# A change to a kernel

A Trainium2 kernel in raw Bass. Each change is traced through the code before it is run; then its result is given, and at the end why.

## The inputs

From the reference program:

~~~python
D_MODEL = 2048
BATCH = 1
SEQ = 256
DEPTH = 1
DEC_BATCH = 8
DEC_SEQ = 4
PAST_LEN = 2048
PAGE_SIZE = 128
N_HEADS = 8
HEAD_DIM = 128
ATTN_WIDTH = N_HEADS * HEAD_DIM
IDX_HEADS = 16
IDX_DIM = 64
TOPK_MAX = 256
CONV_WIDTH = D_MODEL // 2
CONV_K = 3
D_FF = 4 * D_MODEL
N_BUCKETS = 32
MAX_DISTANCE = 128
Q_BLOCK = 64
EPS = 1e-6
SPLITS = (ATTN_WIDTH, ATTN_WIDTH, ATTN_WIDTH,
          IDX_HEADS * IDX_DIM, IDX_DIM, IDX_HEADS,
          CONV_WIDTH, CONV_WIDTH, CONV_WIDTH,
          D_MODEL, D_MODEL)
N_IN = sum(SPLITS)
kernel_name = "hybrid_dsa_shortconv_gated_step"
_drawn_inputs = setup_inputs
def setup_inputs(seed: int = 0) -> dict:
    key = jax.random.key(seed)
    ks = jax.random.split(key, 20)
    n_pages = PAST_LEN // PAGE_SIZE
    n_pool = (DEC_BATCH * n_pages * 5) // 4
    nrm = lambda k, shape, scale: jax.random.normal(k, shape, jnp.float32) * scale
    page_table = jax.random.permutation(ks[0], n_pool)[:DEC_BATCH * n_pages].reshape(DEC_BATCH, n_pages).astype(jnp.int32)
    return {
        "x_prompt": nrm(ks[1], (BATCH, SEQ, D_MODEL), 1.0),
        "x_sample": nrm(ks[2], (DEC_BATCH, DEC_SEQ, D_MODEL), 1.0),
        "cache_k": nrm(ks[3], (DEPTH, n_pool, PAGE_SIZE, N_HEADS, HEAD_DIM), 1.0),
        "cache_v": nrm(ks[4], (DEPTH, n_pool, PAGE_SIZE, N_HEADS, HEAD_DIM), 1.0),
        "cache_kidx": nrm(ks[5], (DEPTH, n_pool, PAGE_SIZE, IDX_DIM), 1.0),
        "state_conv": nrm(ks[6], (DEPTH, DEC_BATCH, CONV_K - 1, CONV_WIDTH), 1.0),
        "page_table": page_table,
        "rel_bias": nrm(ks[7], (N_BUCKETS, N_HEADS), 0.1),
        "norm_mix_g": 1.0 + nrm(ks[8], (DEPTH, D_MODEL), 0.01),
        "w_in": nrm(ks[9], (DEPTH, D_MODEL, N_IN), D_MODEL ** -0.5),
        "conv_w": nrm(ks[10], (DEPTH, CONV_K, CONV_WIDTH), CONV_K ** -0.5),
        "w_pa": nrm(ks[11], (DEPTH, ATTN_WIDTH, D_MODEL), ATTN_WIDTH ** -0.5),
        "w_pb": nrm(ks[12], (DEPTH, CONV_WIDTH, D_MODEL), CONV_WIDTH ** -0.5),
        "w_o": nrm(ks[13], (DEPTH, D_MODEL, D_MODEL), D_MODEL ** -0.5),
        "norm_mlp_g": 1.0 + nrm(ks[14], (DEPTH, D_MODEL), 0.01),
        "w_mlp_in": nrm(ks[15], (DEPTH, D_MODEL, D_FF), D_MODEL ** -0.5),
        "w_mlp_out": nrm(ks[16], (DEPTH, D_FF, D_MODEL), D_FF ** -0.5),
        "norm_final_g": 1.0 + nrm(ks[17], (D_MODEL,), 0.01),
    }
def setup_inputs(seed=0):
    import zlib
    import numpy as np
    out = dict(_drawn_inputs(seed))
    spreads = {}
    factors = {'rel_bias': 42.596,
     'norm_mix_g': 3.937,
     'norm_mlp_g': 37.381,
     'norm_final_g': 31.854,
     'cache_k': 4.249,
     'cache_v': 4.803,
     'cache_kidx': 4.708}
    for name, (base, spread) in spreads.items():
        noise = np.random.default_rng([zlib.crc32(name.encode()), seed]).standard_normal(out[name].shape)
        drawn = base * np.exp(spread * noise) if base else spread * noise
        out[name] = __import__('jax').numpy.asarray(drawn.astype(out[name].dtype))
    for name, factor in factors.items():
        out[name] = (out[name] * factor).astype(out[name].dtype)
    return out
~~~

## The kernel

This version passes the check below. Parts that the changes do not touch are left out, as marked.

~~~python
from contextlib import ExitStack
import concourse.bass as bass
from concourse import mybir
ALU = mybir.AluOpType
ACT = mybir.ActivationFunctionType
F32 = mybir.dt.float32
I32 = mybir.dt.int32
F32R = mybir.dt.float32r
U32 = mybir.dt.uint32
AX_X = mybir.AxisListType.X
P = 128
D = 2048
KT = D // P
SEQ = 256
DB, DT = 8, 4
NS = DB * DT
TOK = SEQ + NS
H, HD = 8, 128
AW = H * HD
IH, ID = 16, 64
CW = 1024
CT = CW // P
DFF = 4 * D
PAST, PS = 2048, 128
NPG = PAST // PS
POOL = DB * NPG * 5 // 4
TOPK = 256
TOPP = 64
NB = 32
UNITS = TOPK // 4
NEG = -3.0e38
MARK = -3.3e38
CUT = -3.2e38
OFF = -1.0e30
EPS = 1e-6
QKS = float(HD) ** -0.5
BUCKET_LO = list(range(17)) + [19, 21, 24, 27, 31, 35, 40, 46, 52, 59, 67, 77, 87, 99, 113]
CK = 8
CN = 256
RING = 4
TW = 384
Q0, K0, V0, QI0, KI0 = 0, AW, 2 * AW, 3 * AW, 4 * AW
WI0 = KI0 + ID
CX0 = WI0 + IH
CB0, CC0, GA0 = CX0 + CW, CX0 + 2 * CW, CX0 + 3 * CW
GB0 = GA0 + D
NIN = GB0 + D
CONST_P = [("ident", P), ("rs", 4 * P), ("rall", P), ("rnew", P), ("s32", NS), ("b4", P), ("ok4", 4),
           ("iota", NPG), ("tpos", 1), ("nd", DT)]
CONST_E = [("onehot", TW), ("amask", DB * P), ("causal", 3 * P), ("pgsel", P), ("r8", 1)]
def offsets(layout):
    at, out = 0, {}
    for name, n in layout:
        out[name] = (at, n)
        at += n
    return out, at
CP, CPW = offsets(CONST_P)
CE, CEW = offsets(CONST_E)
class Chain:
    def __init__(self, eng, sem):
        self.eng, self.sem, self.n, self.base = eng, sem, 0, None
    def __call__(self, ins):
        ins.then_inc(self.sem, 1)
        self.n += 1
        self.eng.wait_ge(self.sem, self.n if self.base is None else self.base + self.n)
    def enter(self, t, per):
        self.base, self.per, self.n0 = t * per, per, self.n
    def leave(self, times):
        assert self.n - self.n0 == self.per, (self.n - self.n0, self.per)
        self.n = self.n0 + self.per * times
        self.base = None
def build(nc, I, O):
    with ExitStack() as ctx:
        place = {}
        top = [-(-nc.sbuf_base // 64) * 64]
        def sb(name, shape, dt=F32, at=None):
            n = 4
            for d in shape[1:]:
                n *= d
            if at is None:
                at, top[0] = top[0], top[0] + -(-n // 32) * 32
            place[name] = at
            return nc.alloc_sbuf_tensor_at(name, shape, dt, offset=at)
        def view(t, a, shape, parts=P):
            n = 1
            for s in shape:
                n *= s
            v = t[0:parts, a:a + n]
            if len(shape) == 1:
                return v
            names = "abcd"[:len(shape)]
            return v.rearrange(f"p ({' '.join(names)}) -> p {' '.join(names)}", **dict(zip(names, shape)))
        wring = sb("wring", [P, RING, CK, CN])
        xT = sb("xT", [P, KT, TOK])
        hA = sb("hA", [P, KT, TOK])
        zB = sb("zB", [P, KT, TOK])
        G = sb("G", [P, 2 * KT * TOK])
# ... lines 98 to 105 left out
        lg = sb("lg", [P, UNITS + 1, H])
# ... lines 107 to 116 left out
        small = sb("small", [P, 64])
# ... lines 118 to 136 left out
        XH, XL = sb("XH", [P, KT, TOK], F32R, at=place["qT"]), sb("XL", [P, KT, TOK], F32R, at=place["uv"])
        YH, YL = sb("YH", [P, KT, TOK], F32R, at=place["hA"]), sb("YL", [P, KT, TOK], F32R, at=place["G"] + 4 * KT * TOK)
        WH = sb("WH", [P, 2, CK, CN], F32R, at=place["wring"] + 2 * 4 * CK * CN)
        WL = sb("WL", [P, 2, CK, CN], F32R, at=place["uv"] + 4 * KT * TOK)
        assert place["uv"] + 4 * KT * TOK + 4 * 2 * CK * CN <= place["vnrep"] + 4 * AW
        def flat(t):
            return t[:].rearrange("p a b -> p (a b)")
        zf, kvf, qf, kf = flat(zB), flat(kv), flat(qT), flat(kT)
# ... lines 145 to 154 left out
        GA, GB = view(G, 0, [KT, TOK]), view(G, KT * TOK, [KT, TOK])
# ... lines 156 to 180 left out
        smx, smt = lps[0][0:H, 0:P], lps[0][0:H, P:P + NS]
        def const(name, rows=P):
            where, t = (CP, cp) if name in CP else (CE, ce)
            a, n = where[name]
            return t[0:rows, a:a + n]
        PM = ctx.enter_context(nc.psum_tensor("PM", [P, 8, 512], F32))
        S = {n: ctx.enter_context(nc.semaphore(n)) for n in (
# ... lines 188 to 195 left out
            "unit_read conv_done tmax_ready tmax_turned tmax_wide tmax_back lg_shifted lg_exp lsum_ready lsum_wide "
            "sp_ready unit_summed o_copied ot_done ot_copied "
            "ul_ready ul_turned ul_copied u_out res_add relu_raw relu_done y_turned y_copied y_out "
            "ptT_in ptT_ready prow_sum prow_ready wh_ready wl_ready xh_ready xl_ready yh_ready yl_ready mix_sum dve_step").split()}
        ld = [ctx.enter_context(nc.semaphore(f"weights_in{i}")) for i in range(RING)]
        ks = [ctx.enter_context(nc.semaphore(f"rows_in{i}")) for i in range(4)]
        pages_in = [ctx.enter_context(nc.semaphore(f"pages_in{i}")) for i in range(DB)]
        tabs = [ctx.enter_context(nc.semaphore(f"table_out{i}")) for i in range(4)]
        scratch = nc.dram_tensor("bias_scratch", [H, P * (TW + 1)], F32, kind="Internal").ap()
        wv = {n: I[n].rearrange("(k p) n -> p k n", p=P) for n in ("w_in", "w_pa", "w_pb", "w_o", "w_mlp_in", "w_mlp_out")}
        SEGS = [QI0, Q0, K0, V0, CX0, CC0, CB0]
        NPAIR = 4 * len(SEGS) + 16
        C_MIX = 2 * NPAIR
        C_WO = C_MIX + 16
        C_MLP = C_WO + 16
        block = ctx.enter_context(nc.Block())
        @block.sync
        def _(eng):
            w = wv["w_in"]
            def half(a, i):
                return a[:, CK * (i % 2):CK * (i % 2) + CK]
            def turn(chunks, used):
                for i, (src, col) in enumerate(chunks):
                    if used is not None:
                        eng.wait_ge(S["chunk_used"], used + i)
                    eng.dma_start(wring[:, i], src[:, :, bass.ds(col, CN)]).then_inc(ld[i], 16)
            def win(col, t):
                return [(half(w, i), t * (2 * CN) + (col + CN * (i // 2))) for i in range(4)]
            eng.dma_start(wk, w[:, :, KI0:KI0 + ID + IH]).then_inc(S["wk_in"], 16)
            turn(win(QI0, 0), None)
            turn(win(QI0, 1), 1)
            for s, col in enumerate(SEGS[1:]):
                with eng.Fori(0, 2) as t:
                    turn(win(col, t), t * 4 + (8 * (s + 1) - RING + 1))
            with eng.Fori(0, 8) as t:
                turn(win(GA0, t), t * 4 + (8 * len(SEGS) - RING + 1))
            def turn2(chunks, split):
                for i, (src, col) in enumerate(chunks):
                    if split is None and i < 2:
                        eng.wait_ge(S["chunk_used"], C_MIX - 3 + i)
                    elif split is None:
                        eng.wait_ge(S["wl_ready"], i - 1)
                    else:
                        eng.wait_ge(S["wl_ready"], split + i)
                    eng.dma_start(wring[:, i % 2], src[:, :, bass.ds(col, CN)]).then_inc(ld[i % 2], 16)
            def mix_chunks(t):
                return [(wv["w_pa" if i % 2 else "w_pb"], t * (2 * CN) + CN * (i // 2)) for i in range(4)]
            turn2(mix_chunks(0), None)
            with eng.Fori(1, 4) as t:
                turn2(mix_chunks(t), t * 4 - 1)
            with eng.Fori(0, 4) as t:
                turn2([(half(wv["w_o"], i), t * (2 * CN) + CN * (i // 2)) for i in range(4)], t * 4 + (C_WO - C_MIX - 1))
# ... lines 248 to 261 left out
        def _(pe):
            def bank(i, a=0, n=512, rows=P, r0=0):
                return PM[r0:r0 + rows, i, a:a + n]
            def transpose(out, in_):
                n = in_.shape[0]
                return pe.transpose(out, in_, cp[0:n, 0:n])
            def product(slot, count, b0, rhs, k0, first, last):
                pe.wait_ge(ld[slot], count)
                for o in range(2):
                    for k in range(CK):
                        m = pe.matmul(bank(b0 + o, 0, TOK), wring[:, slot, k, o * P:o * P + P], rhs[:, k0 + k, :],
                                      start=(first and k == 0), stop=(last and k == CK - 1))
                m.then_inc(S["chunk_used"], 1)
            def win_half(p, half):
                if half == 0 and p >= 2:
                    pe.wait_ge(S["win_evac"], p - 1)
                product((2 * p + half) % 4, 16 * ((2 * p + half) // 4 + 1), 2 * (p % 2), hA, CK * half, half == 0, half == 1)
            def win_turns(p0, times, between=None):
                with pe.Fori(0, times) as t:
                    for i in range(4):
                        if i % 2 == 0:
                            pe.wait_ge(S["win_evac"], t * 2 + (p0 + i // 2 - 1))
                        product(i, t * 16 + 16 * (p0 // 2 + 1), 2 * (i // 2), hA, CK * (i % 2), i % 2 == 0, i % 2 == 1)
                        if between:
                            between(t, i)
            def product3(i, split, b0, rhs, k0, first, last):
                pe.wait_ge(S["wl_ready"], split)
                rh, rl_ = rhs
                for o in range(2):
                    for k in range(CK):
                        wh, wl = (w[:, i % 2, k, o * P:o * P + P] for w in (WH, WL))
                        out = bank(b0 + o, 0, TOK)
                        pe.matmul(out, wh, rh[:, k0 + k, :], start=(first and k == 0), stop=False)
                        pe.matmul(out, wh, rl_[:, k0 + k, :], start=False, stop=False)
                        m = pe.matmul(out, wl, rh[:, k0 + k, :], start=False, stop=(last and k == CK - 1))
                m.then_inc(S["chunk_used"], 1)
            def wide(base, rhs, done, n0, before, m0):
                def turn(t, first):
                    for i in range(4):
                        if first:
                            pe.wait_ge(before, m0 - 1 if i == 0 else m0)
                        elif i % 2 == 0:
                            pe.wait_ge(done, t * 2 + (n0 + i // 2 - 1))
                        product3(i, t * 4 + (base - C_MIX + i + 1), 2 * (i // 2), rhs, CK * (i % 2), i % 2 == 0, i % 2 == 1)
                turn(0, True)
                with pe.Fori(1, 4) as t:
                    turn(t, False)
            def sum_squares(n, b):
                for k in range(KT):
                    pe.wait_ge(S["sq_ready"], KT * n + k + 1)
                    m = pe.matmul(bank(b, 0, TOK), ones[:], (sq if n else hA)[:, k, :], start=(k == 0), stop=(k == KT - 1))
                m.then_inc(S["sumsq"], 1)
# ... lines 314 to 371 left out
            def turn_keys(b):
                pe.wait_ge(pages_in[b], 16)
                for c in range(2):
                    at = 2 * b + c
                    if at >= 3:
                        pe.wait_ge(S["kp_copied"], at - 2)
                    for g in range(4):
                        m = transpose(bank(4 + at % 3, g * P, P), rawk[b][:, 4 * c + g, :])
                    m.then_inc(S["kp_turned"], 1)
            def scores(b, c):
                at = 3 * b + c
                if at >= 2:
                    pe.wait_ge(S["sscore_relu"], at - 1)
                if c < 2:
                    pe.wait_ge(S["kp_copied"], 2 * b + 2)
                for e in range(2 if c < 2 else 1):
                    r = ID * e
                    rhs = kiP[r:r + ID, b % 2, 512 * c:512 * c + 512] if c < 2 else kiT[0:ID, SEQ + DT * b:SEQ + DT * b + DT]
                    m = pe.matmul(PM[r:r + ID, at % 2, 0:rhs.shape[1]], qs2[r:r + ID, b].rearrange("p h t -> p (h t)"), rhs,
                                  start=True, stop=True)
                m.then_inc(S["sscore_done"], 1)
            def combine(b, c):
                at = 3 * b + c
                pe.wait_ge(S["sscore_relu"], at + 1)
                if c < 2:
                    m = pe.matmul(bank(2 + c, 0, 512, 2 * NS), Wc[:, b, :], rl[:, at % 2, :], start=(b == 0), stop=(b == DB - 1))
                else:
                    m = pe.matmul(bank(7, 0, DT, NS), Wc[0:ID, b, 0:NS], rl[0:ID, at % 2, 0:DT], start=(b == 0), stop=(b == DB - 1))
                m.then_inc(S["scomb_done"], 1)
# ... lines 401 to 414 left out
            def next_bank():
                if nat[0] >= 4:
                    pe.wait_ge(S["nat_copied"], nat[0] - 3)
                nat[0] += 1
                return 4 + (nat[0] - 1) % 4
# ... lines 420 to 455 left out
            def prompt_logits(h):
                if h:
                    pe.wait_ge(S["plog_read"], h)
                pe.matmul(bank(4, 0, P), qT[:, h, 0:P], kT[:, h, 0:P], start=True, stop=True)
                pe.matmul(bank(4, P, SEQ), qT[:, h, P:SEQ], kT[:, h, 0:SEQ], start=True, stop=True).then_inc(S["plog_done"], 1)
            def prompt_turn(h):
                pe.wait_ge(S["pprob_ready"], h + 1)
                if h:
                    pe.wait_ge(S["pt_copied"], h)
                for i in range(3):
                    m = transpose(bank(5, i * P, P), lps[h % 2][:, i * P:i * P + P])
                m.then_inc(S["pt_turned"], 1)
            def prompt_out(h):
                pe.wait_ge(S["pt_copied"], h + 1)
                if h:
                    pe.wait_ge(S["po_copied"], h)
                pe.matmul(bank(6, 0, SEQ), Vp[:, 0, h * HD:h * HD + HD], pT[:, 0:SEQ], start=True, stop=False)
                pe.matmul(bank(6, P, P), Vp[:, 1, h * HD:h * HD + HD], pT[:, SEQ:3 * P], start=False, stop=True).then_inc(S["po_done"], 1)
# ... lines 474 to 480 left out
                    prompt_out(j - 1)
            prompt_turn(H - 1)
            prompt_out(H - 1)
            win_turns(28, 4)
            pe.wait_ge(S["ul_ready"], 1)
            pe.wait_ge(S["po_copied"], H)
            for half in range(2):
                for i in range(4):
                    m = transpose(bank(5 + half, i * P, P, 18), ulast[:, 4 * half + i, :])
                m.then_inc(S["ul_turned"], 1)
            pe.wait_ge(S["tmax_ready"], 1)
            transpose(bank(4, 0, P, H), small[:, 0:H]).then_inc(S["tmax_turned"], 1)
            pe.wait_ge(S["tmax_wide"], 1)
            transpose(bank(7, 0, H), smx).then_inc(S["tmax_back"], 1)
            pe.wait_ge(S["lsum_ready"], 1)
            pe.matmul(bank(4, 0, H), const("b4"), small[:, 16:16 + H], start=True, stop=True).then_inc(S["lsum_wide"], 1)
            pe.wait_ge(S["ul_copied"], 2)
            def unit_sum(ring, rows, first=False):
                for h in range(H):
                    m = pe.matmul(PM[0:NS, 6 + h // 4, (h % 4) * HD:(h % 4) * HD + HD], sp[:, ring, h, :], rows[:, h * HD:h * HD + HD],
                                  start=(first and h % 4 == 0), stop=False, skip_group_check=True)
                m.then_inc(S["unit_summed"], 1)
            def v_units(t, i):
                for r in range(4):
                    pe.wait_ge(S["sp_ready"], t * 16 + (4 * i + r + 2))
                    pe.wait_ge(ks[r], t * 64 + 16 * (UNITS // 4 + i + 1))
                    unit_sum((1 + r) % 2, kv[:, r, :])
# ... lines 508 to 516 left out
            def mix_turn(t, first):
                for i in range(4):
                    if first and i < 2:
                        pe.wait_ge(S["xl_ready"], i + 1)
                    elif not first and i % 2 == 0:
                        pe.wait_ge(S["yl_ready"], t * 2 + (i // 2 - 1))
                    product3(i, t * 4 + (i + 1), 4 * (i // 2) + 2 * (i % 2), (XH, XL), CT * (i % 2), True, True)
# ... lines 524 to 544 left out
        def _(act):
            def bank(i, a=0, n=512, rows=P, r0=0):
                return PM[r0:r0 + rows, i, a:a + n]
            def copy(out, in_, **kw):
                return act.activation(out, in_, ACT.Copy, **kw)
# ... lines 550 to 562 left out
            def squares(n, wait):
                for k in range(KT):
                    if wait:
                        act.wait_ge(S["x_copied"], k + 1)
                    act.activation((sq if n else hA)[:, k, :], xT[:, k, :], ACT.Square).then_inc(S["sq_ready"], 1)
            def root(n, b):
                act.wait_ge(S["sumsq"], n + 1)
                if n:
                    act.wait_ge(S["h_ready"], KT * n)
                act.activation(rinv[:], bank(b, 0, TOK), ACT.Sqrt, bias=eps[:, 0:1], scale=1.0 / D).then_inc(S["rms_ready"], 1)
            squares(0, True)
            act.wait_ge(S["gains_turned"], 1)
            copy(gcol[:], bank(0, 0, 3 * KT + 3 * CT)).then_inc(S["gains_copied"], 1)
            act.wait_ge(S["consts_set"], 2)
            root(0, 1)
            for h in range(H):
                act.wait_ge(S["tab_done"], h + 1)
                if h >= 4:
                    act.wait_ge(tabs[h % 4], 16)
                copy(table[:, h % 4, :], bank(6 + h % 2, 0, TW)).then_inc(S["tab_copied"], 1)
                act.wait_ge(S["tab_copied"], h + 1)
                act.dma_start(scratch[h].rearrange("(p w) -> p w", w=TW + 1)[:, 0:TW], table[:, h % 4, :]).then_inc(tabs[h % 4], 16)
# ... lines 585 to 598 left out
            act.wait_ge(S["wc_turned"], 1)
            copy(Wc.rearrange("p a b -> p (a b)"), bank(5, 0, 2 * DB * NS)).then_inc(S["wc_copied"], 1)
            def evac(p, out, func=ACT.Copy):
                act.wait_ge(S["chunk_used"], 2 * p + 2)
                act.activation(out, PM[:, 2 * (p % 2):2 * (p % 2) + 2, 0:TOK], func).then_inc(S["win_evac"], 1)
            for p in range(4):
                evac(p, qiT[:, 2 * p:2 * p + 2, :])
            act.wait_ge(S["win_evac"], 4)
            act.dma_start(qswap[0:ID], qiT[ID:P, :, SEQ:TOK]).then_inc(S["qs_moved"], 16)
            act.dma_start(qswap[ID:P], qiT[0:ID, :, SEQ:TOK]).then_inc(S["qs_moved"], 16)
# ... lines 609 to 638 left out
            def nat(n, out, in_):
                act.wait_ge(S["nat_done"], n + 1)
                copy(out, in_).then_inc(S["nat_copied"], 1)
# ... lines 642 to 663 left out
            def prompt_turned(h):
                act.wait_ge(S["pt_turned"], h + 1)
                if h:
                    act.wait_ge(S["po_done"], h)
                copy(pT[:], bank(5, 0, 3 * P)).then_inc(S["pt_copied"], 1)
            def prompt_copied(h):
                act.wait_ge(S["po_done"], h + 1)
                copy(zB[:, h, 0:SEQ], bank(6, 0, SEQ)).then_inc(S["po_copied"], 1)
# ... lines 672 to 682 left out
                    prompt_copied(j - 1)
            prompt_turned(H - 1)
            prompt_copied(H - 1)
            act.wait_ge(S["conv_done"], 1)
            for p in range(28, 36):
                evac(p, GA[:, 2 * (p - 28):2 * (p - 28) + 2, :], ACT.Sigmoid)
            for half in range(2):
                act.wait_ge(S["ul_turned"], half + 1)
                if half == 0:
                    act.wait_ge(S["tmax_ready"], 1)
                copy(uN[:, 512 * half:512 * half + 512], bank(5 + half, rows=18)).then_inc(S["ul_copied"], 1)
            act.wait_ge(S["ul_copied"], 2)
            act.dma_start(O["conv_prompt"], uN[0:2, :]).then_inc(S["u_out"], 16)
            act.dma_start(O["conv_sample"], uN[2:18, :]).then_inc(S["u_out"], 16)
            act.wait_ge(S["lg_shifted"], 1)
            act.activation(lg[:], lg[:], ACT.Exp).then_inc(S["lg_exp"], 1)
            act.activation(XH[:, 0:CT, :], zB[:, CT:KT, :], ACT.Copy).then_inc(S["xh_ready"], 1)
            for p in range(36, 44):
                evac(p, GB[:, 2 * (p - 36):2 * (p - 36) + 2, :], ACT.Sigmoid)
            def high(c):
                n = c - C_MIX
                act.wait_ge(ld[n % 2], 16 * (C_MIX // 4 + n // 2 + 1))
                act.wait_ge(S["chunk_used"], c - 1)
                copy(WH[:, n % 2], wring[:, n % 2]).then_inc(S["wh_ready"], 1)
            def high_pair(c):
                if c < C_MLP + 32 * (DFF // D):
                    high(c)
                    high(c + 1)
# ... lines 711 to 748 left out
        def _(dve):
            step = Chain(dve, S["dve_step"])
            def bank(i, a=0, n=512, rows=P, r0=0):
                return PM[r0:r0 + rows, i, a:a + n]
# ... lines 753 to 755 left out
            dve.tensor_copy(ptTf[:], ptT[:]).then_inc(S["ptT_ready"], 1)
# ... lines 757 to 762 left out
            def normalise(n):
                dve.wait_ge(S["rms_ready"], n + 1)
                step(dve.tensor_scalar(var, bank(1 if n == 0 else 4, 0, TOK), -0.5 / D, -0.5 * EPS, ALU.mult, ALU.add))
                step(dve.reciprocal(rinv[:], rinv[:]))
                step(dve.tensor_tensor(var, var, rinv[:], ALU.mult))
                step(dve.tensor_tensor(var, var, rinv[:], ALU.mult))
                step(dve.scalar_tensor_tensor(out=rinv[:], in0=var, scalar=1.5, in1=rinv[:], op0=ALU.add, op1=ALU.mult))
                if n == 0:
                    dve.wait_ge(S["gains_copied"], 1)
                for k in range(KT):
                    dve.scalar_tensor_tensor(out=(hN if n else hA)[:, k, :], in0=xT[:, k, :], scalar=gcol[:, KT * n + k:KT * n + k + 1],
                                             in1=rinv[:], op0=ALU.mult, op1=ALU.mult).then_inc(S["h_ready"], 1)
            dve.wait_ge(S["x_copied"], KT)
            normalise(0)
            dve.wait_ge(S["h_ready"], KT)
            step(dve.memset(mask2[:], 0.0))
            dve.wait_ge(S["early_in"], 16)
            dve.wait_ge(S["kiwi_copied"], 3)
            for j in range(DB):
                m = dve.tensor_tensor(Amat[:, j, :].rearrange("p (b h t) -> p b h t", b=2, h=IH),
# ... lines 783 to 908 left out
            step(dve.scalar_tensor_tensor(out=lg[:, UNITS, :], in0=kcol, scalar=QKS, in1=lg[:, UNITS, :], op0=ALU.mult, op1=ALU.add))
            byh = lg[:].rearrange("p u h -> p h u")
            dve.tensor_reduce(small[:, 0:H], byh, AX_X, ALU.max).then_inc(S["tmax_ready"], 1)
            dve.wait_ge(S["win_evac"], 28)
            dve.wait_ge(S["pads_zero"], 1)
            cx = zB[:, CT:KT, :]
            step(dve.tensor_tensor(up[:, :, 2:SEQ + 2], cx[:, :, 0:SEQ], ccT[:, :, 0:SEQ], ALU.mult))
# ... lines 916 to 919 left out
            dve.tensor_copy(ulast[:, :, 0:2], up[:, :, SEQ:SEQ + 2])
            dve.tensor_copy(ulast[:, :, 2:18].rearrange("p i (b j) -> p i b j", j=2), us[:, :, :, 4:6]).then_inc(S["ul_ready"], 1)
            for i in range(CT):
                for j in range(3):
                    tap = gcol[:, 3 * KT + CT * j + i:3 * KT + CT * j + i + 1]
                    pp, ps_ = cx[:, i, 0:SEQ], cx[:, i, SEQ:TOK].rearrange("p (b t) -> p b t", b=DB)
                    if j == 0:
# ... lines 927 to 931 left out
            dve.tensor_tensor(cx, cx, cbT, ALU.mult).then_inc(S["conv_done"], 1)
            dve.wait_ge(S["tmax_turned"], 1)
            step(dve.tensor_reduce(smt, bank(4, 0, P, H).rearrange("p (n s) -> p n s", s=4), AX_X, ALU.max))
            dve.tensor_copy(smx.rearrange("p (n s) -> p n s", s=4), smt.unsqueeze(2).to_broadcast([H, NS, 4])).then_inc(S["tmax_wide"], 1)
            dve.wait_ge(S["tmax_back"], 1)
            dve.tensor_tensor(lg[:], lg[:], bank(7, 0, H).unsqueeze(1).to_broadcast([P, UNITS + 1, H]), ALU.subtract).then_inc(S["lg_shifted"], 1)
            dve.wait_ge(S["lg_exp"], 1)
            dve.tensor_reduce(small[:, 16:16 + H], byh, AX_X, ALU.add).then_inc(S["lsum_ready"], 1)
            dve.wait_ge(S["lsum_wide"], 1)
            step(dve.reciprocal(small[:, 32:32 + H], bank(4, 0, H)))
            step(dve.tensor_tensor(lg[:], lg[:], small[:, 32:32 + H].unsqueeze(1).to_broadcast([P, UNITS + 1, H]), ALU.mult))
            def spread(ring, col):
                dve.tensor_tensor(sp[:, ring], const("s32").unsqueeze(1).to_broadcast([P, H, NS]), col, ALU.mult).then_inc(S["sp_ready"], 1)
            dve.wait_ge(S["ul_turned"], 2)
            spread(0, lg[:, UNITS, :].unsqueeze(2).to_broadcast([P, H, NS]))
            dve.wait_ge(S["xh_ready"], 1)
            dve.tensor_tensor(XL[:, 0:CT, :], zB[:, CT:KT, :], XH[:, 0:CT, :], ALU.subtract).then_inc(S["xl_ready"], 1)
            def spread_turn(t, first):
                for r in range(4):
                    if not (first and r == 0):
                        dve.wait_ge(S["unit_summed"], t * 4 + r)
                    spread((1 + r) % 2, lg[:, bass.ds(t * 4 + r, 1), :].rearrange("p a h -> p (a h)").unsqueeze(2).to_broadcast([P, H, NS]))
            spread_turn(0, True)
            with dve.Fori(1, UNITS // 4) as t:
                spread_turn(t, False)
            def low(i, n):
                dve.wait_ge(S["wh_ready"], n)
                dve.tensor_tensor(WL[:, i % 2], wring[:, i % 2], WH[:, i % 2], ALU.subtract).then_inc(S["wl_ready"], 1)
            dve.wait_ge(S["ot_done"], 1)
            dve.wait_ge(S["u_out"], 32)
# ... lines 962 to 964 left out
            dve.tensor_tensor(XL[:, CT:KT, :], zB[:, 0:H, :], XH[:, CT:KT, :], ALU.subtract).then_inc(S["xl_ready"], 1)
# ... lines 966 to 975 left out
                    dve.tensor_tensor(ga, ga, gb, ALU.add).then_inc(S["mix_sum"], 1)
                    dve.wait_ge(S["yh_ready"], t * 2 + (n + 1))
                    yh, yl = (g[:, bass.ds(t * 4 + 2 * n, 2), :] for g in (YH, YL))
                    dve.tensor_tensor(yl, ga, yh, ALU.subtract).then_inc(S["yl_ready"], 1)
                step.leave(4)
            def residual(base, last=False):
                def pair(t, i, ahead=True):
                    if ahead:
                        for j in range(2):
                            low(j, t * 4 + (base - C_MIX + 2 * i + j + 3))
                    dve.wait_ge(S["chunk_used"], t * 4 + (base + 2 * i + 2))
                    x2 = xT[:, bass.ds(t * 4 + 2 * i, 2), :]
                    dve.tensor_tensor(x2, x2, PM[:, 2 * i:2 * i + 2, 0:TOK], ALU.add).then_inc(S["res_add"], 1)
                with dve.Fori(0, 3 if last else 4) as t:
                    for i in range(2):
                        pair(t, i)
                if last:
                    pair(3, 0)
                    pair(3, 1, False)
            residual(C_WO)
            dve.wait_ge(S["res_add"], 8)
            normalise(1)
            for k in range(0, KT, 2):
                dve.wait_ge(S["xh_ready"], 2 + k // 2 + 1)
                dve.tensor_tensor(XL[:, k:k + 2, :], hN[:, k:k + 2, :], XH[:, k:k + 2, :], ALU.subtract).then_inc(S["xl_ready"], 1)
            for f in range(DFF // D):
# ... lines 1002 to 1010 left out
                        dve.tensor_tensor(yl, tr[:, i], yh, ALU.subtract).then_inc(S["yl_ready"], 1)
# ... lines 1012 to 1022 left out
        def _(pool):
            pool.wait_ge(S["prow_ready"], 1)
            for b in range(DB):
                pool.indirect_dma_start(out=rawk[b].rearrange("p a b -> p (a b)"), out_offset=None, in_=I["cache_kidx"],
                                        in_offset=bass.IndirectOffsetOnAxis(ap=prow[:, b:b + 1], axis=0)).then_inc(pages_in[b], 16)
            pool.wait_ge(S["nat_done"], 14)
            pool.memset(up[:, :, 0:2], 0.0).then_inc(S["pads_zero"], 1)
            pool.wait_ge(S["spread_read"], 1)
            pool.wait_ge(S["nat_copied"], 21)
            pool.wait_ge(S["kv_out"], 32)
            for n in range(2 * UNITS):
                src, u = ("cache_k", n) if n < UNITS else ("cache_v", n - UNITS)
                if 4 <= n < UNITS + 4:
                    pool.wait_ge(S["unit_read"], n - 3)
                elif n >= UNITS + 4:
                    pool.wait_ge(S["unit_summed"], u - 2)
                pool.indirect_dma_start(out=kv[:, n % 4, :], out_offset=None, in_=I[src],
                                        in_offset=bass.IndirectOffsetOnAxis(ap=offs[:, u:u + 1], axis=0)).then_inc(ks[n % 4], 16)
def constants():
    import numpy as np
    f = np.float32
    p, n32 = np.arange(P), np.arange(NS)
    c = {}
    c["ident"] = np.eye(P)
    rs = np.zeros((P, 4, P))
    for s in range(4):
        rs[:NS, s] = (p[None, :] == 4 * n32[:, None] + s)
    c["rs"] = rs.reshape(P, -1)
    c["rall"] = rs.sum(1)
    rnew = np.zeros((P, P))
    rnew[:NS] = (n32[:, None] // 4 == p[None, :] // 16) & (n32[:, None] % 4 == p[None, :] % 4)
    c["rnew"] = rnew
    c["s32"] = (p[:, None] // 4 == n32[None, :])
    c["b4"] = (p[:, None] // 4 == p[None, :] // 4)
    ok = np.zeros((P, 4))
    ok[:NS] = np.arange(4)[None, :] <= (n32 % 4)[:, None]
    c["ok4"] = ok
    c["iota"] = np.broadcast_to(np.arange(NPG), (P, NPG))
    c["tpos"] = (PAST + (p // 4) % 4)[:, None]
    c["nd"] = (np.maximum((p // 4) % 4 - p % 4, 0)[:, None] == np.arange(DT)[None, :])
    far = np.maximum(SEQ - 1 - np.arange(TW), 0)
    lo = np.array(BUCKET_LO)
    bucket = (far[None, :] >= lo[:, None]).sum(0) - 1
    oh = np.zeros((P, TW))
    oh[:NB] = bucket[None, :] == np.arange(NB)[:, None]
    c["onehot"] = oh
    am = np.zeros((P, DB, 2, IH, DT))
    for e in range(2):
        for b in range(DB):
            for t in range(DT):
                am[NS * e + DT * b + t, b, e, :, t] = 1
    c["amask"] = am.reshape(P, -1)
    pg = np.zeros((P, P))
    pg[:NPG] = np.arange(NPG)[:, None] == p[None, :] // 8
    c["pgsel"] = pg
    c["r8"] = (p % 8)[:, None]
    k = np.arange(SEQ)
    c["causal"] = np.concatenate([p[:, None] >= p[None, :], P + p[:, None] >= k[None, :]], 1)
    pack = lambda lay: np.ascontiguousarray(np.concatenate([np.asarray(c[n], f) for n, _ in lay], 1))
    return pack(CONST_P), pack(CONST_E)
_SHAPES = {"x_prompt": (SEQ, D), "x_sample": (NS, D), "cache_k": (POOL * PS, AW), "cache_v": (POOL * PS, AW),
# ... lines 1084 to 1086 left out
_OUTS = [("y_prompt", (SEQ, D), (1, SEQ, D)), ("y_sample", (NS, D), (DB, DT, D)),
# ... lines 1088 to 1091 left out
def kernel(**inputs):
# ... lines 1093 to 1100 left out
    for name, a in arrays.items():
        I[name] = nc.dram_tensor(name, a.shape, mybir.dt.from_np(a.dtype), kind="ExternalInput").ap()
    O = {name: nc.dram_tensor("out_" + name, shape, F32, kind="ExternalOutput").ap() for name, shape, _ in _OUTS}
# ... lines 1104 to 1107 left out
~~~

## The check

Each version is built for the chip and then run in the instruction-level simulator with its race detector on. The run must end, and the outputs must be finite and agree with the reference within bounds. A version can fail by a data race, a semaphore race, a deadlock, NaN or inf, wrong values, a read of memory that it has not written, or a refusal by the build. The simulator fills memory that was never written with NaN and refuses most reads of bytes that still belong to an earlier tile.

## Change 1, to the kernel above

~~~diff
--- before.py
+++ after.py
@@ -138,6 +138,10 @@
         YH, YL = sb("YH", [P, KT, TOK], F32R, at=place["hA"]), sb("YL", [P, KT, TOK], F32R, at=place["G"] + 4 * KT * TOK)
         WH = sb("WH", [P, 2, CK, CN], F32R, at=place["wring"] + 2 * 4 * CK * CN)
         WL = sb("WL", [P, 2, CK, CN], F32R, at=place["uv"] + 4 * KT * TOK)
+        raw = [wring[:, i // 2, CK // 2 * (i % 2):CK // 2 * (i % 2) + CK // 2, :] for i in range(4)]
+        VH = sb("VH", [P, 4, 2, CN], F32R, at=place["wring"] + 2 * 4 * CK * CN)
+        VL = sb("VL", [P, 4, 2, CN], F32R, at=place["wring"] + 3 * 4 * CK * CN)
+        hH, hL = sb("hH", [P, KT, TOK], F32R, at=place["xT"]), sb("hL", [P, KT, TOK], F32R, at=place["hA"])
         assert place["uv"] + 4 * KT * TOK + 4 * 2 * CK * CN <= place["vnrep"] + 4 * AW
         def flat(t):
             return t[:].rearrange("p a b -> p (a b)")
@@ -196,16 +200,19 @@
             "unit_read conv_done tmax_ready tmax_turned tmax_wide tmax_back lg_shifted lg_exp lsum_ready lsum_wide "
             "sp_ready unit_summed o_copied ot_done ot_copied "
             "ul_ready ul_turned ul_copied u_out res_add relu_raw relu_done y_turned y_copied y_out "
-            "ptT_in ptT_ready prow_sum prow_ready wh_ready wl_ready xh_ready xl_ready yh_ready yl_ready mix_sum dve_step").split()}
+            "ptT_in ptT_ready prow_sum prow_ready wh_ready wl_ready xh_ready xl_ready yh_ready yl_ready mix_sum dve_step "
+            "x_saved x_back hh_ready hl_ready vh_ready vl_ready").split()}
         ld = [ctx.enter_context(nc.semaphore(f"weights_in{i}")) for i in range(RING)]
         ks = [ctx.enter_context(nc.semaphore(f"rows_in{i}")) for i in range(4)]
         pages_in = [ctx.enter_context(nc.semaphore(f"pages_in{i}")) for i in range(DB)]
         tabs = [ctx.enter_context(nc.semaphore(f"table_out{i}")) for i in range(4)]
+        x_store = nc.dram_tensor("x_store", [P, KT * TOK], F32, kind="Internal").ap()
         scratch = nc.dram_tensor("bias_scratch", [H, P * (TW + 1)], F32, kind="Internal").ap()
         wv = {n: I[n].rearrange("(k p) n -> p k n", p=P) for n in ("w_in", "w_pa", "w_pb", "w_o", "w_mlp_in", "w_mlp_out")}
         SEGS = [QI0, Q0, K0, V0, CX0, CC0, CB0]
         NPAIR = 4 * len(SEGS) + 16
-        C_MIX = 2 * NPAIR
+        UNIT = 8
+        C_MIX = UNIT * NPAIR
         C_WO = C_MIX + 16
         C_MLP = C_WO + 16
         block = ctx.enter_context(nc.Block())
@@ -214,25 +221,27 @@
             w = wv["w_in"]
             def half(a, i):
                 return a[:, CK * (i % 2):CK * (i % 2) + CK]
-            def turn(chunks, used):
-                for i, (src, col) in enumerate(chunks):
-                    if used is not None:
-                        eng.wait_ge(S["chunk_used"], used + i)
-                    eng.dma_start(wring[:, i], src[:, :, bass.ds(col, CN)]).then_inc(ld[i], 16)
-            def win(col, t):
-                return [(half(w, i), t * (2 * CN) + (col + CN * (i // 2))) for i in range(4)]
+            def win(col, p, t=None):
+                for i in range(4):
+                    if t is not None:
+                        eng.wait_ge(S["vl_ready"], t * UNIT + (UNIT * p + 2 * i - 6))
+                    elif p:
+                        eng.wait_ge(S["vl_ready"], UNIT * p + 2 * i - 6)
+                    c = slice(col, col + CN) if t is None else bass.ds(t * CN + col, CN)
+                    eng.dma_start(raw[i], w[:, CK // 2 * i:CK // 2 * i + CK // 2, c]).then_inc(ld[i], 16)
             eng.dma_start(wk, w[:, :, KI0:KI0 + ID + IH]).then_inc(S["wk_in"], 16)
-            turn(win(QI0, 0), None)
-            turn(win(QI0, 1), 1)
+            win(QI0, 0)
+            with eng.Fori(1, 4) as t:
+                win(QI0, 0, t)
             for s, col in enumerate(SEGS[1:]):
-                with eng.Fori(0, 2) as t:
-                    turn(win(col, t), t * 4 + (8 * (s + 1) - RING + 1))
-            with eng.Fori(0, 8) as t:
-                turn(win(GA0, t), t * 4 + (8 * len(SEGS) - RING + 1))
+                with eng.Fori(0, 4) as t:
+                    win(col, 4 * (s + 1), t)
+            with eng.Fori(0, 16) as t:
+                win(GA0, 4 * len(SEGS), t)
             def turn2(chunks, split):
                 for i, (src, col) in enumerate(chunks):
                     if split is None and i < 2:
-                        eng.wait_ge(S["chunk_used"], C_MIX - 3 + i)
+                        eng.wait_ge(S["vl_ready"], C_MIX - 4 + 2 * i + 2)
                     elif split is None:
                         eng.wait_ge(S["wl_ready"], i - 1)
                     else:
@@ -241,6 +250,8 @@
             def mix_chunks(t):
                 return [(wv["w_pa" if i % 2 else "w_pb"], t * (2 * CN) + CN * (i // 2)) for i in range(4)]
             turn2(mix_chunks(0), None)
+            eng.wait_ge(S["chunk_used"], C_MIX)
+            eng.dma_start(xT[:].rearrange("p k n -> p (k n)"), x_store).then_inc(S["x_back"], 16)
             with eng.Fori(1, 4) as t:
                 turn2(mix_chunks(t), t * 4 - 1)
             with eng.Fori(0, 4) as t:
@@ -265,23 +276,28 @@
             def transpose(out, in_):
                 n = in_.shape[0]
                 return pe.transpose(out, in_, cp[0:n, 0:n])
-            def product(slot, count, b0, rhs, k0, first, last):
-                pe.wait_ge(ld[slot], count)
-                for o in range(2):
-                    for k in range(CK):
-                        m = pe.matmul(bank(b0 + o, 0, TOK), wring[:, slot, k, o * P:o * P + P], rhs[:, k0 + k, :],
-                                      start=(first and k == 0), stop=(last and k == CK - 1))
-                m.then_inc(S["chunk_used"], 1)
-            def win_half(p, half):
-                if half == 0 and p >= 2:
-                    pe.wait_ge(S["win_evac"], p - 1)
-                product((2 * p + half) % 4, 16 * ((2 * p + half) // 4 + 1), 2 * (p % 2), hA, CK * half, half == 0, half == 1)
+            def win_half(p, half, t=None):
+                def at(scale, n):
+                    return n if t is None else t * scale + n
+                if half == 0 and (p >= 2 or t is not None):
+                    pe.wait_ge(S["win_evac"], at(2, p - 1))
+                for j in range(4):
+                    pe.wait_ge(S["vl_ready"], at(2 * UNIT, UNIT * p + 4 * half + j + 1))
+                    if p == 0 and t is None:
+                        pe.wait_ge(S["hl_ready"], CK * half + 2 * j + 2)
+                    for o in range(2):
+                        out = bank(2 * (p % 2) + o, 0, TOK)
+                        for n in range(2):
+                            k = CK * half + 2 * j + n
+                            vh, vl = (v[:, j, n, o * P:o * P + P] for v in (VH, VL))
+                            pe.matmul(out, vh, hH[:, k, :], start=(k == 0), stop=False)
+                            pe.matmul(out, vh, hL[:, k, :], start=False, stop=False)
+                            m = pe.matmul(out, vl, hH[:, k, :], start=False, stop=(k == KT - 1))
+                    m.then_inc(S["chunk_used"], 1)
             def win_turns(p0, times, between=None):
                 with pe.Fori(0, times) as t:
                     for i in range(4):
-                        if i % 2 == 0:
-                            pe.wait_ge(S["win_evac"], t * 2 + (p0 + i // 2 - 1))
-                        product(i, t * 16 + 16 * (p0 // 2 + 1), 2 * (i // 2), hA, CK * (i % 2), i % 2 == 0, i % 2 == 1)
+                        win_half(p0 + i // 2, i % 2, t)
                         if between:
                             between(t, i)
             def product3(i, split, b0, rhs, k0, first, last):
@@ -481,19 +497,26 @@
                     prompt_out(j - 1)
             prompt_turn(H - 1)
             prompt_out(H - 1)
-            win_turns(28, 4)
+            def pairs(p0):
+                for p in (p0, p0 + 1):
+                    win_half(p, 0)
+                    win_half(p, 1)
+            pairs(28)
+            pe.wait_ge(S["tmax_ready"], 1)
+            transpose(bank(4, 0, P, H), small[:, 0:H]).then_inc(S["tmax_turned"], 1)
+            pairs(30)
+            pe.wait_ge(S["tmax_wide"], 1)
+            transpose(bank(7, 0, H), smx).then_inc(S["tmax_back"], 1)
             pe.wait_ge(S["ul_ready"], 1)
             pe.wait_ge(S["po_copied"], H)
             for half in range(2):
                 for i in range(4):
                     m = transpose(bank(5 + half, i * P, P, 18), ulast[:, 4 * half + i, :])
                 m.then_inc(S["ul_turned"], 1)
-            pe.wait_ge(S["tmax_ready"], 1)
-            transpose(bank(4, 0, P, H), small[:, 0:H]).then_inc(S["tmax_turned"], 1)
-            pe.wait_ge(S["tmax_wide"], 1)
-            transpose(bank(7, 0, H), smx).then_inc(S["tmax_back"], 1)
+            pairs(32)
             pe.wait_ge(S["lsum_ready"], 1)
             pe.matmul(bank(4, 0, H), const("b4"), small[:, 16:16 + H], start=True, stop=True).then_inc(S["lsum_wide"], 1)
+            pairs(34)
             pe.wait_ge(S["ul_copied"], 2)
             def unit_sum(ring, rows, first=False):
                 for h in range(H):
@@ -574,7 +597,21 @@
             act.wait_ge(S["gains_turned"], 1)
             copy(gcol[:], bank(0, 0, 3 * KT + 3 * CT)).then_inc(S["gains_copied"], 1)
             act.wait_ge(S["consts_set"], 2)
+            act.dma_start(x_store, xT[:].rearrange("p k n -> p (k n)")).then_inc(S["x_saved"], 16)
             root(0, 1)
+            split = [0]
+            def highs(end):
+                for u in range(split[0], min(end, C_MIX)):
+                    act.wait_ge(ld[u // 2 % 4], 16 * (u // 8 + 1))
+                    if u >= 4:
+                        act.wait_ge(S["chunk_used"], u - 3)
+                    copy(VH[:, u % 4], raw[u // 2 % 4][:, 2 * (u % 2):2 * (u % 2) + 2, :]).then_inc(S["vh_ready"], 1)
+                split[0] = max(split[0], min(end, C_MIX))
+            act.wait_ge(S["x_saved"], 16)
+            for k in range(KT):
+                act.wait_ge(S["h_ready"], k + 1)
+                copy(hH[:, k, :], hA[:, k, :]).then_inc(S["hh_ready"], 1)
+            highs(4)
             for h in range(H):
                 act.wait_ge(S["tab_done"], h + 1)
                 if h >= 4:
@@ -599,7 +636,8 @@
             act.wait_ge(S["wc_turned"], 1)
             copy(Wc.rearrange("p a b -> p (a b)"), bank(5, 0, 2 * DB * NS)).then_inc(S["wc_copied"], 1)
             def evac(p, out, func=ACT.Copy):
-                act.wait_ge(S["chunk_used"], 2 * p + 2)
+                highs(UNIT * p + 12)
+                act.wait_ge(S["chunk_used"], UNIT * p + UNIT)
                 act.activation(out, PM[:, 2 * (p % 2):2 * (p % 2) + 2, 0:TOK], func).then_inc(S["win_evac"], 1)
             for p in range(4):
                 evac(p, qiT[:, 2 * p:2 * p + 2, :])
@@ -683,9 +721,13 @@
                     prompt_copied(j - 1)
             prompt_turned(H - 1)
             prompt_copied(H - 1)
+            def gate(p):
+                g = GA if p < 36 else GB
+                evac(p, g[:, 2 * (p % 36 % 28):2 * (p % 36 % 28) + 2, :], ACT.Sigmoid)
+            highs(UNIT * 30 + 4)
             act.wait_ge(S["conv_done"], 1)
-            for p in range(28, 36):
-                evac(p, GA[:, 2 * (p - 28):2 * (p - 28) + 2, :], ACT.Sigmoid)
+            for p in range(28, 32):
+                gate(p)
             for half in range(2):
                 act.wait_ge(S["ul_turned"], half + 1)
                 if half == 0:
@@ -696,9 +738,11 @@
             act.dma_start(O["conv_sample"], uN[2:18, :]).then_inc(S["u_out"], 16)
             act.wait_ge(S["lg_shifted"], 1)
             act.activation(lg[:], lg[:], ACT.Exp).then_inc(S["lg_exp"], 1)
+            for p in range(32, 36):
+                gate(p)
             act.activation(XH[:, 0:CT, :], zB[:, CT:KT, :], ACT.Copy).then_inc(S["xh_ready"], 1)
             for p in range(36, 44):
-                evac(p, GB[:, 2 * (p - 36):2 * (p - 36) + 2, :], ACT.Sigmoid)
+                gate(p)
             def high(c):
                 n = c - C_MIX
                 act.wait_ge(ld[n % 2], 16 * (C_MIX // 4 + n // 2 + 1))
@@ -776,6 +820,10 @@
             normalise(0)
             dve.wait_ge(S["h_ready"], KT)
             step(dve.memset(mask2[:], 0.0))
+            dve.wait_ge(S["kiwi_done"], 1)
+            for k in range(KT):
+                dve.wait_ge(S["hh_ready"], k + 1)
+                dve.tensor_tensor(hL[:, k, :], hA[:, k, :], hH[:, k, :], ALU.subtract).then_inc(S["hl_ready"], 1)
             dve.wait_ge(S["early_in"], 16)
             dve.wait_ge(S["kiwi_copied"], 3)
             for j in range(DB):
@@ -909,6 +957,16 @@
             step(dve.scalar_tensor_tensor(out=lg[:, UNITS, :], in0=kcol, scalar=QKS, in1=lg[:, UNITS, :], op0=ALU.mult, op1=ALU.add))
             byh = lg[:].rearrange("p u h -> p h u")
             dve.tensor_reduce(small[:, 0:H], byh, AX_X, ALU.max).then_inc(S["tmax_ready"], 1)
+            def unit_low(u, t=None):
+                dve.wait_ge(S["vh_ready"], u + 1 if t is None else t * 8 + (u + 1))
+                r = raw[u // 2 % 4][:, 2 * (u % 2):2 * (u % 2) + 2, :]
+                dve.tensor_tensor(VL[:, u % 4], r, VH[:, u % 4], ALU.subtract).then_inc(S["vl_ready"], 1)
+            def unit_lows(first, end):
+                for u in range(first, end):
+                    unit_low(u)
+            U0 = UNIT * 28
+            dve.wait_ge(S["vl_ready"], U0)
+            unit_lows(U0, U0 + 4)
             dve.wait_ge(S["win_evac"], 28)
             dve.wait_ge(S["pads_zero"], 1)
             cx = zB[:, CT:KT, :]
@@ -920,6 +978,7 @@
             dve.tensor_copy(ulast[:, :, 0:2], up[:, :, SEQ:SEQ + 2])
             dve.tensor_copy(ulast[:, :, 2:18].rearrange("p i (b j) -> p i b j", j=2), us[:, :, :, 4:6]).then_inc(S["ul_ready"], 1)
             for i in range(CT):
+                unit_lows(U0 + 4 + 2 * i, U0 + 6 + 2 * i)
                 for j in range(3):
                     tap = gcol[:, 3 * KT + CT * j + i:3 * KT + CT * j + i + 1]
                     pp, ps_ = cx[:, i, 0:SEQ], cx[:, i, SEQ:TOK].rearrange("p (b t) -> p b t", b=DB)
@@ -933,27 +992,37 @@
             dve.wait_ge(S["tmax_turned"], 1)
             step(dve.tensor_reduce(smt, bank(4, 0, P, H).rearrange("p (n s) -> p n s", s=4), AX_X, ALU.max))
             dve.tensor_copy(smx.rearrange("p (n s) -> p n s", s=4), smt.unsqueeze(2).to_broadcast([H, NS, 4])).then_inc(S["tmax_wide"], 1)
+            unit_lows(U0 + 20, U0 + 36)
             dve.wait_ge(S["tmax_back"], 1)
             dve.tensor_tensor(lg[:], lg[:], bank(7, 0, H).unsqueeze(1).to_broadcast([P, UNITS + 1, H]), ALU.subtract).then_inc(S["lg_shifted"], 1)
+            unit_lows(U0 + 36, U0 + 40)
             dve.wait_ge(S["lg_exp"], 1)
             dve.tensor_reduce(small[:, 16:16 + H], byh, AX_X, ALU.add).then_inc(S["lsum_ready"], 1)
+            unit_lows(U0 + 40, U0 + 52)
             dve.wait_ge(S["lsum_wide"], 1)
             step(dve.reciprocal(small[:, 32:32 + H], bank(4, 0, H)))
             step(dve.tensor_tensor(lg[:], lg[:], small[:, 32:32 + H].unsqueeze(1).to_broadcast([P, UNITS + 1, H]), ALU.mult))
             def spread(ring, col):
                 dve.tensor_tensor(sp[:, ring], const("s32").unsqueeze(1).to_broadcast([P, H, NS]), col, ALU.mult).then_inc(S["sp_ready"], 1)
+            unit_lows(U0 + 52, U0 + 60)
             dve.wait_ge(S["ul_turned"], 2)
             spread(0, lg[:, UNITS, :].unsqueeze(2).to_broadcast([P, H, NS]))
+            unit_lows(U0 + 60, U0 + 68)
             dve.wait_ge(S["xh_ready"], 1)
             dve.tensor_tensor(XL[:, 0:CT, :], zB[:, CT:KT, :], XH[:, 0:CT, :], ALU.subtract).then_inc(S["xl_ready"], 1)
-            def spread_turn(t, first):
-                for r in range(4):
-                    if not (first and r == 0):
-                        dve.wait_ge(S["unit_summed"], t * 4 + r)
-                    spread((1 + r) % 2, lg[:, bass.ds(t * 4 + r, 1), :].rearrange("p a h -> p (a h)").unsqueeze(2).to_broadcast([P, H, NS]))
-            spread_turn(0, True)
-            with dve.Fori(1, UNITS // 4) as t:
-                spread_turn(t, False)
+            def spread_turn(n, t=None):
+                for v in range(4 * n, 4 * n + 4):
+                    at = v if t is None else t * 8 + v
+                    if v < UNITS - 4:
+                        unit_low(U0 + 68 + v, t)
+                    if v or t is not None:
+                        dve.wait_ge(S["unit_summed"], at)
+                    spread((1 + v) % 2, lg[:, bass.ds(at, 1), :].rearrange("p a h -> p (a h)").unsqueeze(2).to_broadcast([P, H, NS]))
+            spread_turn(0)
+            with dve.Fori(0, UNITS // 8 - 1) as t:
+                spread_turn(1, t)
+                spread_turn(2, t)
+            spread_turn(UNITS // 4 - 1)
             def low(i, n):
                 dve.wait_ge(S["wh_ready"], n)
                 dve.tensor_tensor(WL[:, i % 2], wring[:, i % 2], WH[:, i % 2], ALU.subtract).then_inc(S["wl_ready"], 1)
@@ -992,6 +1061,7 @@
                 if last:
                     pair(3, 0)
                     pair(3, 1, False)
+            dve.wait_ge(S["x_back"], 16)
             residual(C_WO)
             dve.wait_ge(S["res_add"], 8)
             normalise(1)
@@ -1025,8 +1095,17 @@
             for b in range(DB):
                 pool.indirect_dma_start(out=rawk[b].rearrange("p a b -> p (a b)"), out_offset=None, in_=I["cache_kidx"],
                                         in_offset=bass.IndirectOffsetOnAxis(ap=prow[:, b:b + 1], axis=0)).then_inc(pages_in[b], 16)
+            done = [0]
+            def lows(n):
+                for u in range(done[0], n):
+                    pool.wait_ge(S["vh_ready"], u + 1)
+                    r = raw[u // 2 % 4][:, 2 * (u % 2):2 * (u % 2) + 2, :]
+                    pool.tensor_tensor(VL[:, u % 4], r, VH[:, u % 4], ALU.subtract).then_inc(S["vl_ready"], 1)
+                done[0] = n
+            lows(UNIT * 16 + 4)
             pool.wait_ge(S["nat_done"], 14)
             pool.memset(up[:, :, 0:2], 0.0).then_inc(S["pads_zero"], 1)
+            lows(UNIT * 19)
             pool.wait_ge(S["spread_read"], 1)
             pool.wait_ge(S["nat_copied"], 21)
             pool.wait_ge(S["kv_out"], 32)
@@ -1038,6 +1117,8 @@
                     pool.wait_ge(S["unit_summed"], u - 2)
                 pool.indirect_dma_start(out=kv[:, n % 4, :], out_offset=None, in_=I[src],
                                         in_offset=bass.IndirectOffsetOnAxis(ap=offs[:, u:u + 1], axis=0)).then_inc(ks[n % 4], 16)
+                if n < UNITS:
+                    lows(min(UNIT * 28, UNIT * 20 + n + 1))
 def constants():
     import numpy as np
     f = np.float32
~~~

### Trace

1. Hunks in order.
 - Allocations: `raw` (four views of `wring[:, 0:2]`), `VH`, `VL` over the rest of `wring`, `hH` over `xT`, `hL` over `hA`.
 - Six new semaphores; DRAM `x_store`; `UNIT = 8`; `C_MIX = UNIT * NPAIR` in place of `2 * NPAIR`.
 - sync: `win` loads one pair per call, `ld[i]` +16 for each of four raw pieces; `turn2` waits on `vl_ready`; `x_back` reload of `xT`.
 - PE: `win_half` with three matmuls per k, `chunk_used` once per unit; transposes interleaved with `pairs(28..34)`.
 - ACT: `x_store` save, `hH`, `highs`, `evac` counts, `gate`.
 - DVE: `hL`, `unit_low(s)`, `spread_turn`, wait on `x_back`.
 - Pool: `lows` up to unit 224.

2. Placement. `wring` is 4*8*256*4 = 32768 bytes. `raw` covers bytes 0..16383, `VH` starts at 16384 with 4*2*256*4 = 8192 bytes, and `VL` starts at 24576 with 8192 bytes. The three are disjoint and end at 32768. `WH` (16384 bytes from 16384) overlays `VH` and `VL`, so the handover to the mix phase needs a check in step 8.

3. `hH` over `xT`. Does ACT overwrite `xT` while it is still needed? `act.dma_start(x_store, xT...)` follows `squares(0, True)`, which waited for every `x_copied`; `act.wait_ge(S["x_saved"], 16)` precedes the copies; `act.wait_ge(S["h_ready"], k + 1)` follows the DVE read of `xT[:, k]`. The column k overwritten is the one already read. `hL[:, k]` is written in place over `hA[:, k]`, after `hh_ready` k+1 and `kiwi_done`. The kiwi matmuls and the first window calls on PE are left out, so their order is not judged.

4. Unit rings. Unit u uses `raw[u // 2 % 4]` and slot `u % 4`.
 - For u = 4, ACT waits `chunk_used` 1, so unit 0's PE reads of slot 0 are over.
 - Pool's `VL[:, 0]` write for u = 4 waits `vh_ready` 5, which lies behind that same wait.
 - Middle, u = 100: `chunk_used` 97 covers unit 96.
 - Last, u = 351: `chunk_used` 348 covers unit 347.
 - sync for pair p, piece i, needs units 8(p-1)+2i and +1 split, hence `vl_ready` 8p+2i-6, which is the line's number: p=1,i=0 gives 2; p=43,i=3 gives 344.
 The ring closes.

5. Two producers of `vl_ready`. Pool's last call is `lows(min(UNIT * 28, UNIT * 20 + n + 1))`; n = 63 gives 224. DVE does `dve.wait_ge(S["vl_ready"], U0)` with U0 = 224 before its own increments, so the engines never increment out of order. DVE's units run 224..243 in the conv part (U0+4+2i to U0+6+2i, i=7 ends at U0+20), then 260, 264, 276, 284, 292, and `spread_turn` covers U0+68+v for v < 60, ending at 351. The Fori trips: t from 0 to 6, v = 4..11 with offset 8t, reach 59; the tail v = 60..63 adds none. All 352 units are produced once.

6. ACT against DVE around the gates. Is there a cycle? `highs(UNIT * 30 + 4)` gives units to 243 before `conv_done`; unit 243 needs `chunk_used` 240, pairs 28 and 29, whose evacuation needs are `win_evac` 27 and 28, already given. DVE finishes 243 and signals `conv_done`. PE then serves `tmax_turned`; DVE goes on to 259, and `evac(31)` runs `highs(260)`. DVE's 260..263 come after `lg_shifted`, and ACT reaches them through `gate(32)` after the Exp, while DVE's next wait `lg_exp` comes later. No cycle in these lines. The `gate` index p % 36 % 28 gives 0..7 for 28..35 and again for 36..43.

7. `chunk_used` scale. `m.then_inc(S["chunk_used"], 1)` is inside `for j in range(4)` after the o loop: four per half, eight per pair, 44 pairs (7 segments * 4 + 16), total 352 = `C_MIX`. `evac(p)` waits 8p+8. Consistent. `x_back` starts at `chunk_used` 352, after PE's last read of `hH`, and DVE waits for it before `residual`.

8. Handover of `WH`. `high(352)` waits `chunk_used` 351, yet `WH[:, 0]` covers all of `VH`, including slot 3 of unit 351. Is that a race? ACT ran `gate(43)` earlier in its program, which waited for `chunk_used` 352, so the write is behind PE. Loads into `wring[:, 0]` wait `vl_ready` 350 (348 would suffice), and those into `wring[:, 1]` wait 352. Both are safe.

9. `C_MIX` in other expressions. It moved from 2*44 = 88 to 352. `chunk_used`-based uses followed the new scale. One use counts loads instead: in `high`, an unchanged context line in the diff, `act.wait_ge(ld[n % 2], 16 * (C_MIX // 4 + n // 2 + 1))`. Before the change, each turn of four chunks covered two pairs and gave each `ld[i]` one +16; 44 pairs made 22 increments, and 88 // 4 = 22. Agreement. After the change, `win` does `.then_inc(ld[i], 16)` once per pair for each i:
 - `win(QI0, 0)` 1 pair, `Fori(1, 4)` 3, six segments * 4 = 24, `Fori(0, 16)` 16: total 44.
 - `ld[0]` is therefore 44*16 = 704 when the windows end. `highs` uses that scale: u = 351 waits 16*(43+1) = 704.
 `high(352)` has n = 0 and waits `ld[0]` >= 16*(352//4 + 0 + 1) = 16*89 = 1424.

10. Can `ld[0]` still reach 1424? sync issues mix chunk 0: `ld[0]` becomes 720; chunk 1: `ld[1]` becomes 720. Chunk 2 waits `eng.wait_ge(S["wl_ready"], i - 1)`, that is 1. `wl_ready` comes from DVE's `low`, whose first line waits `wh_ready`; the printed increment of `wh_ready` is the one at the end of `high`, past the wait for 1424. sync is stopped behind chunk 2, so no later DMA on `ld[0]` is issued. ACT waits for `ld[0]`, sync for `wl_ready`, DVE for `wh_ready`, and PE's mix `product3` waits `wl_ready` 1. The cycle is closed on every schedule. The calls of `high_pair`, which calls `high`, lie in left-out lines, but the first chunk must be c = `C_MIX` for `WH` slot 0 to serve mix chunk 0.

11. Remaining places. The `spread` waits `unit_summed` at v, as before, and `v_units` counts on PE are unchanged. Pool's new `tensor_tensor` operands are all SBUF, which satisfies the Trainium skill's SBUF/PSUM page rule that GpSimd cannot touch PSUM.

12. Weighing. The rings, aliases and producer split hold in the printed lines. The certain fault is the stale load count in `high`: 1424 awaited against 720 available, with the supplier blocked in turn. Earlier printed phases show no race met first. The forecast is a hang at the start of the mix phase, after all 352 window units.

Verdict before the run: it deadlocks (chance of passing: 3 in 100).

### Result

The version deadlocked.

~~~text
DeadlockException: Deadlock detected!
simulate(): machine quiescent with 21 timeline(s) still parked — deadlock:
  Core 0: ACT waits for SP, SP waits for DVE, DVE waits for PE, PE waits for ACT.
  The program has branches, so an instruction said to be still to come may never run.
  Core 0: ACT is stuck at I-10725 (EventSemaphore, just before kernel.py:572): weights_in0 (Sem204) is 720 and must be >= 1424. SP I-455 (DMACopy, kernel.py:249) would add 16, but SP is stuck at it; 20 more instructions would add to it.
  Core 0: SP is stuck at I-455 (DMACop
~~~

## Trying a fix

Step 9 found it: `high` awaits weights_in0 at 16 * (352 // 4 + 1) = 1424, while 44 window loads and mix chunk 0 give 720. `C_MIX` now counts units, so the base must be `NPAIR`, the loads per slot. The message is cut inside the SP entry.

~~~diff
--- before.py
+++ after.py
@@ -746,5 +746,5 @@
             def high(c):
                 n = c - C_MIX
-                act.wait_ge(ld[n % 2], 16 * (C_MIX // 4 + n // 2 + 1))
+                act.wait_ge(ld[n % 2], 16 * (NPAIR + n // 2 + 1))
                 act.wait_ge(S["chunk_used"], c - 1)
                 copy(WH[:, n % 2], wring[:, n % 2]).then_inc(S["wh_ready"], 1)
~~~

For n = 0 and n = 1 the wait becomes 16 * 45 = 720, which the first mix loads supply; every second chunk then adds 16 on each slot, as the formula does. The remaining printed uses of `C_MIX` count units or chunks and keep their scale. The risk lies after the first `high`: the handover to `WH`, the `x_back` reload and left-out lines have not run yet. The printed waits order the first two. Chance of passing: 84 in 100.

The patched version passed the check.

The run confirms the load count: every wait on weights_in0 and weights_in1 is met, and the mix phase and all after it pass, though not on a chip. The patch cures the fault. It adds no ordering beyond the loads that `high` reads, and it keeps all of the change. The printed lines show no second place to mend. The `WH` handover and the `x_back` reload, named as risks, passed as well.

## Why change 1 failed

A wait for at least a count ends only if the increments that do not themselves depend on that wait can reach the count. The rule comes from the code and the message. Before the change `C_MIX` was 2 * 44 = 88, and 88 // 4 matched the 22 increments of each `ld[i]`, because each `turn` of four chunks covered two pairs. A chip would hang too, by the code's own arithmetic; not run there.

The trace in hindsight. The forecast was right, by the right cause. Step 9 decided it, and step 10 found the count at which the semaphore stops.

Step 10 is false in "DVE for `wh_ready`" and in "PE's mix `product3` waits `wl_ready` 1" as links of the cycle: the message has DVE waiting for PE and PE waiting for ACT, so DVE likely had not reached `low` and sat at `ot_done`. That step also rested on left-out calls of `high_pair`; the message confirms the 1424 that step 9 computed and the 720 of step 10.

The pass of the patched version settles, for the simulator, the left-out order of PE's early reads against `hL` in step 3.

To carry over. When a change redefines a base constant such as `C_MIX`, or how many increments a semaphore gets, recompute every unchanged wait whose count rests on either, beginning with its first trip.
